# A change to a kernel

A Trainium2 kernel in Tile. Each change is traced through the code before it is run; then its result is given, and at the end why.

## The inputs

From the reference program:

~~~python
D_MODEL = 1024
BATCH = 1
SEQ = 512
DEPTH = 2
D_NSA = 512
D_LRU = 512
D_CONV = 512
D_MIX = D_NSA + D_LRU + D_CONV
HEAD_DIM = 64
N_HEADS = D_NSA // HEAD_DIM
N_KV = 2
N_REP = N_HEADS // N_KV
KV_W = N_KV * HEAD_DIM
L_CMP = 32
S_CMP = 16
CMP_HIDDEN = 256
L_SLC = 64
K_SEL = 16
WINDOW = 512
Q_BLOCK = 128
N_BRANCH = 3
ROPE_THETA = 10000.0
LRU_BLOCKS = 8
LRU_BLOCK_W = D_LRU // LRU_BLOCKS
LRU_CONV = 4
LRU_C = 8.0
CONV_K = 31
EPS = 1e-6
NEG = -1e30
FORCE = 1e4
COL_SIZES = (D_NSA, KV_W, KV_W, KV_W, KV_W, KV_W, KV_W, N_HEADS * N_BRANCH,
             D_NSA, D_LRU, D_LRU, D_CONV, D_CONV, D_CONV)
N_IN = D_NSA * 2 + KV_W * 6 + N_HEADS * N_BRANCH + D_LRU * 2 + D_CONV * 3
kernel_name = "hybrid_nsa_rglru_conformer_parallel"
_drawn_inputs = setup_inputs
def setup_inputs(seed: int = 0) -> dict:
    key = jax.random.key(seed)
    ks = jax.random.split(key, 24)
    f32 = jnp.float32
    nrm = lambda k, shape, s: jax.random.normal(k, shape, f32) * s
    u = jax.random.uniform(ks[13], (DEPTH, D_LRU), f32, 0.9, 0.999)
    sg = u ** (1.0 / LRU_C)
    lam = jnp.log(sg / (1.0 - sg))
    return {
        "x": jax.random.normal(ks[0], (BATCH, SEQ, D_MODEL), f32),
        "positions": jnp.broadcast_to(jnp.arange(SEQ, dtype=jnp.int32), (BATCH, SEQ)),
        "norm_g": 1.0 + nrm(ks[1], (DEPTH, D_MODEL), 0.02),
        "w_in": nrm(ks[2], (DEPTH, D_MODEL, N_IN), D_MODEL ** -0.5),
        "b_gate": nrm(ks[3], (DEPTH, N_HEADS * N_BRANCH), 0.02),
        "cmp_pos": nrm(ks[4], (DEPTH, 2, L_CMP, HEAD_DIM), 0.02),
        "cmp_w1": nrm(ks[5], (DEPTH, 2, L_CMP * HEAD_DIM, CMP_HIDDEN), (L_CMP * HEAD_DIM) ** -0.5),
        "cmp_w2": nrm(ks[6], (DEPTH, 2, CMP_HIDDEN, HEAD_DIM), CMP_HIDDEN ** -0.5),
        "lru_conv_w": nrm(ks[7], (DEPTH, LRU_CONV, D_LRU), LRU_CONV ** -0.5),
        "lru_conv_b": nrm(ks[8], (DEPTH, D_LRU), 0.02),
        "lru_w_a": nrm(ks[9], (DEPTH, LRU_BLOCKS, LRU_BLOCK_W, LRU_BLOCK_W), LRU_BLOCK_W ** -0.5),
        "lru_b_a": nrm(ks[10], (DEPTH, D_LRU), 0.02),
        "lru_w_i": nrm(ks[11], (DEPTH, LRU_BLOCKS, LRU_BLOCK_W, LRU_BLOCK_W), LRU_BLOCK_W ** -0.5),
        "lru_b_i": nrm(ks[12], (DEPTH, D_LRU), 0.02),
        "lru_lam": lam,
        "conv_dw_w": nrm(ks[14], (DEPTH, CONV_K, D_CONV), CONV_K ** -0.5),
        "conv_dw_b": nrm(ks[15], (DEPTH, D_CONV), 0.02),
        "conv_ln_g": 1.0 + nrm(ks[16], (DEPTH, D_CONV), 0.02),
        "conv_ln_b": nrm(ks[17], (DEPTH, D_CONV), 0.02),
        "conv_w_pw2": nrm(ks[18], (DEPTH, D_CONV, D_CONV), D_CONV ** -0.5),
        "w_out": nrm(ks[19], (DEPTH, D_MIX, D_MODEL), D_MIX ** -0.5),
        "final_g": 1.0 + nrm(ks[20], (D_MODEL,), 0.02),
    }
def setup_inputs(seed=0):
    import zlib
    import numpy as np
    out = dict(_drawn_inputs(seed))
    spreads = {}
    factors = {'norm_g': 4.4,
     'b_gate': 8.0,
     'cmp_pos': 8.0,
     'lru_b_a': 22.215,
     'lru_b_i': 8.0,
     'conv_dw_b': 4.775,
     'conv_ln_g': 8.0,
     'conv_ln_b': 8.0,
     'final_g': 8.762}
    for name, (base, spread) in spreads.items():
        noise = np.random.default_rng([zlib.crc32(name.encode()), seed]).standard_normal(out[name].shape)
        drawn = base * np.exp(spread * noise) if base else spread * noise
        out[name] = __import__('jax').numpy.asarray(drawn.astype(out[name].dtype))
    for name, factor in factors.items():
        out[name] = (out[name] * factor).astype(out[name].dtype)
    return out
~~~

## The kernel

This version passes the check below. Parts that the changes do not touch are left out, as marked.

~~~python
from contextlib import ExitStack
from types import SimpleNamespace
import concourse.bass as bass
import concourse.tile as tile
from concourse import mybir
from concourse._compat import with_exitstack
F32 = mybir.dt.float32
F32R = mybir.dt.float32r
BF16 = mybir.dt.bfloat16
I32 = mybir.dt.int32
AF = mybir.ActivationFunctionType
OP = mybir.AluOpType
AX = mybir.AxisListType
T = 512
DM = 1024
DEPTH = 2
NIN = 4376
EPS = 1e-6
BIG = 1e30
COL = dict(q=0, k_c=512, v_c=640, k_s=768, v_s=896, k_w=1024, v_w=1152, z_nsa=1304, u_lru=1816, z_lru=2328,
           glu_a=2840, glu_b=3352, z_conv=3864)
TWO_PI = 6.283185307179586
def split_two_pi():
    import numpy as np
    parts, rest = [], TWO_PI
    for _ in range(3):
        m = np.float32(rest)
        bits = np.array([m], np.float32).view(np.uint32) & np.uint32(0xFFFFF000)
        p = float(bits.view(np.float32)[0])
        parts.append(p)
        rest -= p
    return parts
LAST_ROWS = "s10 c s00 r30 s01 r20 d r10 t00 o0 t01 s11 v00 v01 r21 L N2 t10 W t11 r31 N3 o1 v10 v11 T2 r11 N1 r01 " \
            "T3 r00 N0 V2 T1 V3 T0 V1 V0"
START = "q3 c3 e3 p30 p31 q2 c2 w0 e2 t30 p20 t31 q1 p21 c1 w1 e1 t20 p10 t21 q0 p11 c0 w2 e0 t10 p00 t11 p01 t00 t01"
@with_exitstack
def tile_hybrid_trunk(ctx, tc, x_in, positions, norm_g, w_in, b_gate, cmp_pos, cmp_w1, cmp_w2, lru_conv_w,
                      lru_conv_b, lru_w_a, lru_b_a, lru_w_i, lru_b_i, lru_lam, conv_dw_w, conv_dw_b, conv_ln_g,
                      conv_ln_b, conv_w_pw2, w_out, final_g, inv_freq, out):
    nc = tc.nc
    ctx.enter_context(nc.allow_non_contiguous_dma(reason="small parameter vectors"))
    V, S, G, PE, SP = nc.vector, nc.scalar, nc.gpsimd, nc.tensor, nc.sync
    const = ctx.enter_context(tc.tile_pool(name="const", bufs=1))
    main = ctx.enter_context(tc.tile_pool(name="main", bufs=1))
    wpool = ctx.enter_context(tc.tile_pool(name="wpool", bufs=2))
    work = ctx.enter_context(tc.tile_pool(name="work", bufs=2))
    psum = ctx.enter_context(tc.tile_pool(name="psum", bufs=2, space=bass.MemoryType.PSUM))
    TAGS = dict(h=4, p=10, P=4, t=16)
    def big(name, dt=F32, tag="t"):
        return main.tile([128, 512], dt, name=name, tag=tag, bufs=TAGS[tag])
    def pair(name, dt=F32):
        return main.tile([128, 2, 512], dt, name=name, tag="p", bufs=TAGS["p"])
    def quad(name):
        return main.tile([128, 4, 512], F32R, name=name, tag="h", bufs=TAGS["h"])
    ident = const.tile([128, 128], F32, name="ident")
    identb = const.tile([128, 128], BF16, name="identb")
    zeros, one = (lambda z: (z[:, :192], z[0:1, 384:]))(big("zeros"))
    ones = const.tile([128, 1], F32, name="ones")
    mask = const.tile([128, 512], BF16, name="mask")
    maskb = mask[:, 384:]
    cmask = const.tile([128, 4, 32], BF16, name="cmask")
    seen = const.tile([128, 1], F32, name="seen")
# ... lines 63 to 65 left out
    power = const.tile([128, 1], F32, name="power")
# ... lines 67 to 76 left out
    fold = const.tile([124, 2, 32], F32, name="fold")
# ... lines 78 to 82 left out
    vcz = const.tile([128, 2, 2, 64], F32R, name="vcz")
    G.memset(vcz.bitcast(F32), 0.0)
    saved = [tc.dram_tile([128, 2, 512], F32, name=f"xs{t}") for t in range(4)]
    def load_x(l, X, order):
        for t in order:
            X[t] = pair(f"x{t}")
            SP.dma_start(out=X[t], in_=saved[t] if l else x_in[0, t * 128:(t + 1) * 128, :].rearrange(
                "p (a c) -> p a c", a=2))
        return X
    ctab = const.tile([128, 512], F32, name="ctab")
    stab = const.tile([128, 512], F32, name="stab")
    def rope_tables():
        c1, c2, c3 = split_two_pi()
        inv = const.tile([128, 2], F32, name="inv")
        SP.dma_start(out=inv, in_=inv_freq)
        pi = big("pi", I32)
        SP.dma_start(out=pi, in_=bass.AP(tensor=positions.tensor, offset=positions.offset, ap=[[0, 128], [1, 512]]))
        ang = big("ang")
        V.tensor_copy(ang, pi)
        V.tensor_scalar(ang, ang, inv[:, 0:1], None, op0=OP.mult)
        ki = big("ki", I32)
        V.tensor_scalar(ki, ang, 1.0 / TWO_PI, None, op0=OP.mult)
        kf = big("kf")
        V.tensor_copy(kf, ki)
        khi = big("khi", I32)
        V.tensor_scalar(khi, ki, 12, 12, op0=OP.arith_shift_right, op1=OP.arith_shift_left)
        kh = big("kh")
        V.tensor_copy(kh, khi)
        kl = big("kl")
        V.tensor_tensor(kl, kf, kh, op=OP.subtract)
        for c in (c1, c2, c3):
            for k in (kh, kl):
                V.scalar_tensor_tensor(ang, k, -c, ang, op0=OP.mult, op1=OP.add)
        V.tensor_scalar(ang, ang, 3.1415925, -3.1415925, op0=OP.min, op1=OP.max)
        S.activation(stab, ang, AF.Sin)
        V.tensor_scalar(stab, stab, inv[:, 1:2], None, op0=OP.mult)
        S.activation(ctab, ang, AF.Sin, scale=0.5)
        V.tensor_tensor(ctab, ctab, ctab, op=OP.mult)
        V.tensor_scalar(ctab, ctab, -2.0, 1.0, op0=OP.mult, op1=OP.add)
    def cast(out, in_):
        S.copy(out, in_)
    def lower(out, in_, hi, eng=None):
        (eng or V).tensor_tensor(out, in_, hi.bitcast(F32), op=OP.subtract)
    def raw_tile():
        return wpool.tile([128, 2048], F32, name="raw", tag="raw", bufs=2)
    def w_cols(l, *cols, rows=(0, 8)):
        k0, nk = rows
        n = sum(c[1] for c in cols)
        r = raw_tile()[:, :nk * n].rearrange("p (k c) -> p k c", k=nk)
        o = 0
        for c, m in cols:
            SP.dma_start(out=r[:, :, o:o + m],
                         in_=w_in[l, k0 * 128:(k0 + nk) * 128, c:c + m].rearrange("(k p) c -> p k c", p=128))
            o += m
        return r
    def w_tiles(l, name):
        for a in range(2):
            r = w_cols(l, (COL[name] + a * 256, 256))
            for i in range(2):
                yield w_pair(r, i * 128)
    def w_split(src, into=None):
        if into:
            hi, lo = into
        else:
            hi = wpool.tile([128, 1024], F32R, name="whi", tag="whi", bufs=3)
            lo = wpool.tile([128, 1024], F32R, name="wlo", tag="wlo", bufs=3)
            hi, lo = (w.rearrange("p (k c) -> p k c", k=src.shape[1]) for w in (hi, lo))
        cast(hi, src)
        lower(lo, src, hi)
        return hi, lo
    def w_pair(r, c0):
        parts = w_split(r[:, :, c0:c0 + 128])
        return [[part[:, k, :] for k in range(8)] for part in parts]
    turn = [0]
    def acc(wide=False):
        turn[0] += 1
        if wide and turn[0] % 2:
            return psum.tile([128, 512], F32, name="acc", tag="ps", bufs=3)
        return psum.tile([128, 512], F32, name="acc", tag="acc", bufs=2)
    def proj(Hh, Hl, w):
        p = acc(True)
        hi, lo = w
        n = 0
        for k in range(8):
            for w, h in ((hi, Hh), (hi, Hl), (lo, Hh)):
                PE.matmul(p, w[k], h[k], start=n == 0, stop=n == 23)
                n += 1
        return p
    def root_seed(y, v4):
        s = work.tile([128, 2], F32, name="nw", tag="nw", bufs=4)
        G.tensor_tensor(y, v4, power, op=OP.pow)
        V.tensor_scalar(s[:, 0:1], v4, -1.0, None, op0=OP.mult)
        return s
    def root_step(y, s):
        V.scalar_tensor_tensor(s[:, 1:2], y, s[:, 0:1], y, op0=OP.mult, op1=OP.mult)
        V.scalar_tensor_tensor(y, s[:, 1:2], 3.0, y, op0=OP.add, op1=OP.mult)
    def rsqrt(y, v4):
        root_step(y, root_seed(y, v4))
    def rms_norm(x, gb, name, last=False):
        y = pair(name)
        ss = work.tile([128, 4], F32, name="ss", tag="ss", bufs=4)
# ... lines 184 to 196 left out
    def load_g(ap):
        g = pair("g")
        SP.dma_start(out=g, in_=bass.AP(tensor=ap.tensor, offset=ap.offset, ap=[[0, 128], [512, 2], [1, 512]]))
        return g
    def opening(l, X):
# ... lines 202 to 204 left out
        WV, wv, hs, ss, sd = [None] * 8, [], {}, {}, {}
        def load_wv(*rows):
            wv.append(w_cols(l, (COL["v_s"], 128), (COL["v_w"], 152), rows=rows))
        def load_bg():
            o.bg = work.tile([128, 24], F32, name="bg", tag="bg", bufs=1)
            SP.dma_start(out=o.bg, in_=bass.AP(tensor=b_gate.tensor, offset=b_gate[l].offset, ap=[[0, 128], [1, 24]]))
        def loads():
            load_wv(0, 6)
            load_wv(6, 2)
            o.gb = load_g(norm_g[l])
            load_bg()
        def turned(t, n):
            p = psum.tile([128, 4, 128], F32, name="pt", tag="tr", bufs=2)
            for k in range(4):
                PE.transpose(p[:, k, :], hs[t][:, n, k * 128:(k + 1) * 128], ident)
            sl = slice(t * 128, (t + 1) * 128)
            o.last = [S.copy(H2[0][n][:, :, sl], p),
                      V.tensor_tensor(H2[1][n][:, :, sl], p, H2[0][n][:, :, sl].bitcast(F32), op=OP.subtract)]
        def value_weights(j):
            n = 3 if j < 2 else 2
            src = wv[j][:, :n] if len(wv) == 3 else wv[j // 2][:, 3 * j % 6:3 * j % 6 + n, :]
            hi, lo = (main.tile([128, 4 if j == 2 else 2, 512], F32R, name="wv",
                                tag=(f"kh{j}", f"kl{j}")[w] if j < 2 else f"qs{w}", bufs=1) for w in range(2))
            hi, lo = (w.rearrange("p a b -> p (a b)")[:, :n * 280].rearrange("p (k c) -> p k c", k=n) for w in (hi, lo))
            cast(hi, src)
            lower(lo, src, hi)
            WV[3 * j:3 * j + n] = [(hi[:, k], lo[:, k]) for k in range(n)]
        def norm(t):
            SP.dma_start(out=saved[t], in_=X[t])
            hs[t] = rms_norm(X[t], o.gb, "hnat", t == 0)
        def values(t):
            p = acc()
            sl = slice(t * 128, (t + 1) * 128)
            m = 0
            for k in range(8):
                for w, h in ((WV[k][0], o.Hh), (WV[k][0], o.Hl), (WV[k][1], o.Hh)):
                    PE.matmul(p[:, 0:280], h[k][:, sl], w, start=m == 0, stop=m == 23)
                    m += 1
            v = main.tile([128, 4, 2, 64], F32R, name="vv", tag="vv", bufs=4)
            pv = p[:, 0:256].rearrange("p (b d) -> p b d", b=4)
            S.copy(v[:, :, 0, :], pv)
            V.tensor_tensor(v[:, :, 1, :], pv, v[:, :, 0, :].bitcast(F32), op=OP.subtract)
            o.VV[t] = v
            gt = main.tile([128, 24], F32, name="gt", tag="gt", bufs=4)
            V.tensor_tensor(gt, p[:, 256:280], o.bg, op=OP.add)
            S.activation(gt, gt, AF.Tanh, scale=0.5)
            V.tensor_scalar(gt, gt, 0.5, 0.5, op0=OP.mult, op1=OP.add)
            o.GT[t] = gt
        def turned_tile(t):
            for n in range(2):
                turned(t, n)
        def weights():
            for j in range(3):
                value_weights(j)
# ... lines 259 to 270 left out
        gp = [psum.tile([128, 512], F32, name="acc", tag="ps", bufs=3) for n in range(2)]
        for n in range(2):
            PE.matmul(gp[n], one, grow[:, n * 512:(n + 1) * 512], start=True, stop=True)
        def squares(t):
            hs[t] = pair("hnat")
            ss[t] = work.tile([128, 4], F32, name="ss", tag="ss", bufs=4)
            S.activation(hs[t], X[t], AF.Square, accum_out=ss[t][:, 0:1])
        def seed(t):
            V.tensor_scalar(ss[t][:, 3:4], ss[t][:, 0:1], 4.0 / DM, 4.0 * EPS, op0=OP.mult, op1=OP.add)
            sd[t] = root_seed(ss[t][:, 2:3], ss[t][:, 3:4])
        def product(t, n):
            V.scalar_tensor_tensor(hs[t][:, n], X[t][:, n], ss[t][:, 2:3], gp[n], op0=OP.mult, op1=OP.mult)
        steps = dict(q=squares, c=seed, e=lambda t: root_step(ss[t][:, 2:3], sd[t]), p=product, t=turned, w=value_weights)
        with tc.manual_schedule(engines={mybir.EngineType.Activation, mybir.EngineType.DVE}):
            for step in START.split():
                steps[step[0]](*map(int, step[1:]))
        for t in (3, 2, 1, 0):
            values(t)
        return o
    def layer(l, X, o):
        Hh, Hl, VV, GT = o.Hh, o.Hl, o.VV, o.GT
        def chan(name, src2d, n):
            t = main.tile([128, 4, n], F32, name=name, tag=name, bufs=1)
            nat = big("nat")
            SP.dma_start(out=nat[:n], in_=src2d)
            p = psum.tile([128, 4, 32], F32, name="pt", tag="tr", bufs=2)
            for ct in range(4):
                PE.transpose(p[:, ct, :n], nat[:n, ct * 128:(ct + 1) * 128], ident[:n, :n])
            V.tensor_copy(t, p[:, :, :n])
            return t
        dww = chan("dww", conv_dw_w[l], 31)
        V.tensor_scalar(dww, dww, 0.5, None, op0=OP.mult)
        prm = main.tile([128, 4, 16], F32, name="prm", tag="prm", bufs=1)
        nat = big("nat")
        for i, a in enumerate((conv_dw_b, conv_ln_g, conv_ln_b, lru_conv_b, lru_b_a, lru_b_i, lru_lam)):
            SP.dma_start(out=nat[i:i + 1], in_=a[l:l + 1, :])
        SP.dma_start(out=nat[7:11], in_=lru_conv_w[l])
        pp = psum.tile([128, 4, 32], F32, name="pt", tag="tr", bufs=2)
        for ct in range(4):
            PE.transpose(pp[:, ct, :11], nat[:11, ct * 128:(ct + 1) * 128], ident[:11, :11])
        V.tensor_copy(prm[:, :, :11], pp[:, :, :11])
        DWB, LNG, LNB, LCB, LBA, LBI, LAM, LCW, CA, CN, HBA, HBI = 0, 1, 2, 3, 4, 5, 6, 7, 11, 12, 13, 14
        sp = work.tile([128, 4, 6], F32, name="sp", tag="sp", bufs=1)
        lam = prm[:, :, LAM]
        V.tensor_scalar(sp[:, :, 0], lam, -1.0, None, op0=OP.mult)
        V.tensor_tensor(sp[:, :, 1], lam, sp[:, :, 0], op=OP.min)
        S.activation(sp[:, :, 1], sp[:, :, 1], AF.Exp)
        V.tensor_scalar(sp[:, :, 2], sp[:, :, 1], 2.0, None, op0=OP.add)
        V.reciprocal(sp[:, :, 2], sp[:, :, 2])
        V.tensor_tensor(sp[:, :, 1], sp[:, :, 1], sp[:, :, 2], op=OP.mult)
        V.tensor_tensor(sp[:, :, 2], sp[:, :, 1], sp[:, :, 1], op=OP.mult)
        V.tensor_scalar(sp[:, :, 3], sp[:, :, 2], 1.0 / 17, None, op0=OP.mult)
        for c in (15, 13, 11, 9, 7, 5, 3):
            V.scalar_tensor_tensor(sp[:, :, 3], sp[:, :, 3], 1.0 / c, sp[:, :, 2], op0=OP.add, op1=OP.mult)
        V.scalar_tensor_tensor(sp[:, :, 3], sp[:, :, 3], 1.0, sp[:, :, 1], op0=OP.add, op1=OP.mult)
        V.tensor_scalar(sp[:, :, 4], sp[:, :, 0], 0.0, None, op0=OP.max)
        V.scalar_tensor_tensor(sp[:, :, 5], sp[:, :, 3], 2.0, sp[:, :, 4], op0=OP.mult, op1=OP.add)
        V.tensor_scalar(prm[:, :, CA], sp[:, :, 5], -4.0, None, op0=OP.mult)
        V.tensor_scalar(prm[:, :, CN], sp[:, :, 5], 4.0, None, op0=OP.mult)
        SG, CONV, KV, KH, KL, XC, R, IG, HL, QS, ZN, ML32, ZC, NT, SW, ML, MC = ([] for _ in range(17))
        MN = {}
        wab = []
        def conv_taps(ct, taps):
            u, a = CONV[ct]
            for j in taps:
                s = 30 - j
                V.scalar_tensor_tensor(a[:, s:], u[:, :T - s], dww[:, ct, j:j + 1], a[:, s:], op0=OP.mult, op1=OP.add)
        def halves(p, u, us, scale):
            S.activation(u, p, AF.Copy, scale=scale)
            for b in range(4):
                c = b ^ 1
                S.copy(us[b * 32:b * 32 + 32], u[c * 32:c * 32 + 32])
            V.tensor_tensor(u, u, ctab, op=OP.mult)
        def rope_pair(r, scale):
            u, us = pair("ru"), pair("rs")
            for i in range(2):
                halves(proj(Hh, Hl, w_pair(r, i * 128)), u[:, i], us[:, i], scale)
            V.tensor_tensor(us, us, stab.unsqueeze(1).to_broadcast([128, 2, 512]), op=OP.mult)
            V.tensor_tensor(u, u, us, op=OP.add)
            return u, us
        def split_pair(u, us):
            cast(us.bitcast(F32R), u)
            V.tensor_tensor(u.bitcast(F32R), u, us, op=OP.subtract)
            return us, u
        def out_weights(kt0, n, pairs=False):
            r = raw_tile().rearrange("p (k c) -> p k c", k=4)
            SP.dma_start(out=r, in_=w_out[l, kt0 * 128:(kt0 + 4) * 128, n * 512:(n + 1) * 512]
                         .rearrange("(k p) c -> p k c", p=128))
            W = []
            for k in (0, 2):
                hi, lo = w_split(r[:, k:k + 2], [pair("ow", F32R) for _ in range(2)] if pairs and k else None)
                W += [(hi[:, i], lo[:, i]) for i in range(2)]
            return W
        def out_rows(X, t, n, W, M):
            p = acc()
            mh, ml = M
            m = 0
            for k in range(4):
                for w, h in ((W[k][0], mh), (W[k][0], ml), (W[k][1], mh)):
                    PE.matmul(p, h[:, k], w, start=m == 0, stop=m == 11)
                    m += 1
            V.tensor_tensor(X[t][:, n], X[t][:, n], p, op=OP.add)
        def out_proj(X, kt0, M):
            for n in range(2):
                W = out_weights(kt0, n)
                for t in (3, 2, 1, 0):
                    out_rows(X, t, n, W, [m[:, :, t * 128:(t + 1) * 128] for m in M])
        KC = main.tile([128, 2, 2, 32], F32R, name="kc", tag="kc", bufs=1)
        KCH, KCL = KC[:, 0], KC[:, 1]
        def do_glu():
            wb, wa = w_tiles(l, "glu_b"), w_tiles(l, "glu_a")
            for c0 in range(0, 4, 2):
                for ct in (c0, c0 + 1):
                    p = proj(Hh, Hl, next(wb))
                    sg = big(f"sg{ct}")
                    S.activation(sg, p, AF.Tanh, scale=0.5)
                    SG.append(sg)
                for ct in (c0, c0 + 1):
                    p = proj(Hh, Hl, next(wa))
                    u = SG[ct]
                    V.scalar_tensor_tensor(u, u, 1.0, p, op0=OP.add, op1=OP.mult)
                    a = big(f"cv{ct}")
                    S.activation(a, u, AF.Identity, scale=dww[:, ct, 30:31], bias=prm[:, ct, DWB:DWB + 1])
                    CONV.append((u, a))
        KR, QR = [], []
        def do_k():
            KR.append(rope_pair(w_cols(l, (COL["k_s"], 128), (COL["k_w"], 128)), 1.0))
        def do_ks():
            hi, lo = split_pair(*KR[0])
            KH[:] = [main.tile([128, 2, 512], F32R, name=f"KH{g}", tag=f"kh{g}", bufs=1) for g in range(2)]
            KL[:] = [main.tile([128, 2, 512], F32R, name=f"KL{g}", tag=f"kl{g}", bufs=1) for g in range(2)]
            for g in range(2):
                for o in range(2):
                    SP.dma_start(out=KH[g][o * 64:o * 64 + 64].bitcast(F32), in_=hi[g * 64:g * 64 + 64])
                    SP.dma_start(out=KL[g][o * 64:o * 64 + 64].bitcast(F32), in_=lo[g * 64:g * 64 + 64])
        def do_kv():
            r = w_cols(l, (COL["k_c"], 256))
            for c in range(2):
# ... lines 409 to 411 left out
                if c == 0:
# ... lines 413 to 415 left out
                    V.tensor_tensor(dv, *(x.rearrange("p (m s) -> p m s", s=2) for x in (u, us)), op=OP.add)
                else:
                    S.copy(dv, p.rearrange("p (m s) -> p m s", s=2))
                KV.append(d)
        def do_lru_w():
            wab[:] = [big(f"wab{i}").rearrange("p (c j) -> p c j", c=4) for i in range(2)]
            for i, w in enumerate((lru_w_a, lru_w_i)):
                G.memset(wab[i], 0.0)
                for s in range(2):
                    SP.dma_start(out=wab[i][s * 64:s * 64 + 64, :, s * 64:s * 64 + 64],
                                 in_=w[l].rearrange("(c s) i j -> s i c j", s=2)[s])
        def u_lru(ct, w):
            p = proj(Hh, Hl, w)
            u = big("lu")
            S.copy(u, p)
            xc = big(f"xc{ct}")
            S.activation(xc, p, AF.Identity, scale=prm[:, ct, LCW + 3:LCW + 4], bias=prm[:, ct, LCB:LCB + 1])
            for j in range(3):
                s = 3 - j
                V.scalar_tensor_tensor(xc[:, s:], u[:, :T - s], prm[:, ct, LCW + j:LCW + j + 1], xc[:, s:],
                                       op0=OP.mult, op1=OP.add)
            XC.append(xc)
        def do_q():
            QS[:] = [main.tile([128, 4, 512], F32R, name=f"QS{o}", tag=f"qs{o}", bufs=1) for o in range(2)]
            for a in range(2):
                QR.append(rope_pair(w_cols(l, (COL["q"] + a * 256, 256)), -0.125))
        def do_qs(a):
            hi, lo = split_pair(*QR[a])
            for o in range(2):
                for part, half in ((hi, o), (lo, 1 - o)):
                    SP.dma_start(out=QS[o][half * 64:half * 64 + 64, a * 2:a * 2 + 2].bitcast(F32),
                                 in_=part[o * 64:o * 64 + 64])
        RP, GP = [], []
        def gate(ct):
            if ct == 0:
                V.tensor_scalar(prm[:, :, HBA:HBA + 2], prm[:, :, LBA:LBA + 2], 0.5, None, op0=OP.mult)
            if ct % 2 == 0:
                RP.append(pair("rr"))
                GP.append(pair("rg"))
            r, ig = RP[-1][:, ct % 2], GP[-1][:, ct % 2]
            p = acc()
            PE.matmul(p, wab[0][:, ct, :], XC[ct], start=True, stop=True)
            S.activation(r, p, AF.Tanh, scale=0.5, bias=prm[:, ct, HBA:HBA + 1])
            p = acc()
            PE.matmul(p, wab[1][:, ct, :], XC[ct], start=True, stop=True)
            S.activation(ig, p, AF.Tanh, scale=0.5, bias=prm[:, ct, HBI:HBI + 1])
            V.scalar_tensor_tensor(ig, ig, 1.0, XC[ct], op0=OP.add, op1=OP.mult)
# ... lines 463 to 466 left out
            V.scalar_tensor_tensor(r, sq, 1.0, r, op0=OP.add, op1=OP.mult)
            R.append(r)
            IG.append(ig)
        def do_scan():
            for ct in range(4):
                V.scalar_tensor_tensor(IG[ct], IG[ct], 0.5, R[ct], op0=OP.mult, op1=OP.mult)
                V.tensor_tensor_scan(XC[ct], XC[ct], IG[ct], 0.0, op0=OP.mult, op1=OP.add)
                HL.append(XC[ct])
        def z_nsa():
            for ct, w in enumerate(w_tiles(l, "z_nsa")):
                p = proj(Hh, Hl, w)
                if ct % 2 == 0:
                    ZN.append(pair("zn"))
                z = ZN[-1][:, ct % 2]
                S.activation(z, p, AF.Tanh, scale=0.5)
                V.scalar_tensor_tensor(z, z, 1.0, p, op0=OP.add, op1=OP.mult)
                yield
        def do_u_lru():
            for ct, w in enumerate(w_tiles(l, "u_lru")):
                u_lru(ct, w)
                if ct >= 2:
                    gate(ct - 2)
            for ct in range(4 - 2, 4):
                gate(ct)
            with tc.manual_schedule(engines={mybir.EngineType.Activation}):
                for rp in RP:
                    S.activation(rp, rp, AF.Sqrt)
        def z_lru():
            for ct, w in enumerate(w_tiles(l, "z_lru")):
                p = proj(Hh, Hl, w)
                z = big("z")
                S.activation(z, p, AF.Tanh, scale=0.5)
                V.scalar_tensor_tensor(z, z, 1.0, p, op0=OP.add, op1=OP.mult)
                V.scalar_tensor_tensor(HL[ct], z, 0.5, HL[ct], op0=OP.mult, op1=OP.mult)
                ML32.append(HL[ct])
                yield
        def do_z_conv():
            for ct, w in enumerate(w_tiles(l, "z_conv")):
                p = proj(Hh, Hl, w)
                z = big("zc")
                S.activation(z, p, AF.Tanh, scale=0.5)
                V.scalar_tensor_tensor(z, z, 1.0, p, op0=OP.add, op1=OP.mult)
                ZC.append(z)
        CMP = {}
        def do_prep(c):
            pos = work.tile([16, 128], F32, name="pos", tag="oe", bufs=1)
            SP.dma_start(out=pos, in_=cmp_pos[l, c].rearrange("(j s) d -> j (s d)", s=2))
            pt = psum.tile([128, 16], F32, name="pt", tag="tr", bufs=2)
            PE.transpose(pt, pos, ident[:16, :16])
            posT = work.tile([128, 16], F32, name="posT", tag="posT", bufs=1)
# ... lines 517 to 522 left out
            for hf in range(2):
# ... lines 524 to 528 left out
                M = pair("cMs", F32R).rearrange("p a b -> p (a b)")[:, :992].rearrange("p (j n) -> p j n", j=8)
# ... lines 530 to 532 left out
        def do_main(c, between):
# ... lines 534 to 536 left out
            ph = psum.tile([128, 256], F32, name="pt", tag="tr", bufs=2)
            for hf in range(2):
# ... lines 539 to 542 left out
                M = CMP[c, hf]
                for a in range(2):
                    hi, lo = w_split(r[:, 4 * a:4 * a + 4, :])
                    for k in range(4):
                        j = 4 * a + k
                        for w in (hi, lo):
                            PE.matmul(ph[:124], M[:, j], w[:, k], start=hf == 0 and j == 0 and w is hi,
                                      stop=hf == 1 and j == 7 and w is lo)
            hs = big("hs")[:124, :256]
            S.copy(hs, ph[:124])
            ph = psum.tile([128, 2, 64], F32, name="pt", tag="tr", bufs=2)
            for a in range(2):
                PE.matmul(ph[:, a], hs[:, a * 128:a * 128 + 128], fold.rearrange("p g n -> p (g n)"), start=True,
                          stop=True)
            hid = work.tile([128, 2, 64], F32, name="hid", tag="m")
            S.activation(hid, ph, AF.Tanh, scale=0.5)
            V.scalar_tensor_tensor(hid, hid, 1.0, ph, op0=OP.add, op1=OP.mult)
            if c == 0:
                pk = psum.tile([128, 2, 32], F32, name="pt", tag="tr", bufs=2)
                for a in range(2):
                    PE.matmul(pk.rearrange("p g n -> p (g n)"), w2[:, a].rearrange("p o d -> p (o d)"), hid[:, a, :],
                              start=a == 0, stop=a == 1)
                S.activation(KCH, pk, AF.Copy, scale=0.5)
                V.scalar_tensor_tensor(KCL, pk, 0.5, KCH.bitcast(F32), op0=OP.mult, op1=OP.subtract)
            else:
                pk = psum.tile([64, 64], F32, name="pt", tag="tr", bufs=2)
                for a in range(2):
                    PE.matmul(pk, hid[:, a, :], w2[:, a, 0, :], start=a == 0, stop=a == 1)
                for g in range(2):
                    b = slice(g * 32, g * 32 + 32)
# ... lines 573 to 576 left out
        def do_conv():
            for ct in range(4):
                conv_taps(ct, range(30))
        def do_ml():
            ML[:] = [quad("mlh"), quad("mll")]
            for ct in range(4):
                cast(ML[0][:, ct], ML32[ct])
                lower(ML[1][:, ct], ML32[ct], ML[0][:, ct])
        def do_ln():
            for t in range(4):
                p = psum.tile([128, 512], F32, name="pt", tag="tr", bufs=2)
                for ct in range(4):
                    PE.transpose(p[:, ct * 128:(ct + 1) * 128], CONV[ct][1][:, t * 128:(t + 1) * 128], ident)
                st = work.tile([128, 6], F32, name="st", tag="st")
                mv = work.tile([128, 4], F32, name="mv", tag="mv")
                V.bn_stats(st, p)
                V.bn_aggr(mv[:, 0:2], st)
                V.tensor_scalar(mv[:, 1:2], mv[:, 1:2], 4.0, 4.0 * EPS, op0=OP.mult, op1=OP.add)
                rsqrt(mv[:, 2:3], mv[:, 1:2])
                nt = big("nt")
                V.scalar_tensor_tensor(mv[:, 3:4], mv[:, 0:1], -1.0, mv[:, 2:3], op0=OP.mult, op1=OP.mult)
                S.activation(nt, p, AF.Identity, scale=mv[:, 2:3], bias=mv[:, 3:4])
                NT.append(nt)
            SWP = [[pair(f"sw{w}", F32R) for _ in range(2)] for w in range(2)]
            SW[:] = [[SWP[w][ct // 2][:, ct % 2] for w in range(2)] for ct in range(4)]
            for ct in range(4):
                p = psum.tile([128, 512], F32, name="pt", tag="tr", bufs=2)
                for t in range(4):
                    PE.transpose(p[:, t * 128:(t + 1) * 128], NT[t][:, ct * 128:(ct + 1) * 128], ident)
                y = big("y")
                s = big("s")
                S.activation(y, p, AF.Identity, scale=prm[:, ct, LNG:LNG + 1], bias=prm[:, ct, LNB:LNB + 1])
                S.activation(s, y, AF.Tanh, scale=0.5)
                V.scalar_tensor_tensor(s, s, 1.0, y, op0=OP.add, op1=OP.mult)
                cast(SW[ct][0], s)
                lower(SW[ct][1], s, SW[ct][0])
        def do_pw2():
            MC[:] = [quad("mch"), quad("mcl")]
            pw = None
            for ct in range(4):
                if ct % 2 == 0:
                    pw = [None] * 4
                    for a in range(2):
                        pwa = big("pwr").rearrange("p (k c) -> p k c", k=2)
                        SP.dma_start(out=pwa, in_=conv_w_pw2[l, a * 256:(a + 1) * 256, ct * 128:ct * 128 + 256]
                                     .rearrange("(k p) c -> p k c", p=128))
                        hi, lo = w_split(pwa, [big("pw", F32R).rearrange("p (k c) -> p k c", k=2) for _ in range(2)])
                        for k in range(2):
                            pw[a * 2 + k] = (hi[:, k], lo[:, k])
                p = acc()
                cs = slice((ct % 2) * 128, (ct % 2) * 128 + 128)
                m = 0
                for k in range(4):
                    for w, h in ((pw[k][0], SW[k][0]), (pw[k][0], SW[k][1]), (pw[k][1], SW[k][0])):
                        PE.matmul(p, w[:, cs], h, start=m == 0, stop=m == 11)
                        m += 1
                V.scalar_tensor_tensor(ZC[ct], ZC[ct], 0.25, p, op0=OP.mult, op1=OP.mult)
                cast(MC[0][:, ct], ZC[ct])
                lower(MC[1][:, ct], ZC[ct], MC[0][:, ct])
        def do_attn():
            GA = [GT[i].rearrange("p (h b) -> p h b", b=3) for i in range(4)]
            def compressed_weights(i):
                gates = GA[i]
                qs = slice(i * 128, (i + 1) * 128)
                pc = psum.tile([128, 4, 2, 2, 32], F32, name="pt", tag="tr", bufs=2)
                for h in range(8):
                    r, g = h % 4, h // 4
                    PE.matmul(pc[:, r, g], QS[h % 2][:, h // 2, qs], KC[:, :, g, :], start=h == 0, stop=False)
                pc = pc.rearrange("p r g w n -> p (r g) w n")
                PE.matmul(pc[:, :, 0, :], identb, cmask[:, i, :].unsqueeze(1).to_broadcast([128, 8, 32]), start=False,
                          stop=True)
                cs = work.tile([128, 8, 32], F32, name="cs", tag="cp")
                S.copy(cs, pc[:, :, 1, :])
                V.tensor_tensor(cs, pc[:, :, 0, :], cs, op=OP.add)
                sm = work.tile([128, 3, 8], F32, name="sm", tag="sm", bufs=4)
                V.tensor_reduce(sm[:, 0, :], cs, axis=AX.X, op=OP.min)
                cp = work.tile([128, 8, 32], F32, name="cp", tag="cp")
                G.tensor_tensor(cs, cs, sm[:, 0, :].unsqueeze(2).to_broadcast([128, 8, 32]), op=OP.subtract)
                S.activation(cp, cs, AF.Exp, scale=-1.0)
                V.tensor_reduce(sm[:, 1, :], cp, axis=AX.X, op=OP.add)
                V.reciprocal(sm[:, 2, :], sm[:, 1, :])
                rg = sm[:, 2, :].rearrange("p (r g) -> p r g", g=2)
                V.tensor_tensor(rg, rg, gates[:, :, 0].rearrange("p (g r) -> p r g", g=2), op=OP.mult)
                if i == 0:
                    V.tensor_scalar(sm[:, 2, :], sm[:, 2, :], seen, None, op0=OP.mult)
                V.tensor_tensor(cp, cp, sm[:, 2, :].unsqueeze(2).to_broadcast([128, 8, 32]), op=OP.mult)
                return cp
            def turned_compressed(cp):
                pt = psum.tile([128, 2, 128], F32, name="pt", tag="tr", bufs=2)
                for a in range(2):
                    PE.transpose(pt[:, a, :], cp[:, 4 * a:4 * a + 4, :].rearrange("p h n -> p (h n)"), ident)
                CT = big("ct", F32R).rearrange("p (a s q) -> p a s q", a=2, s=2)
                ch = work.tile([128, 2, 128], F32R, name="ch", tag="m")
                dn, up = slice(0, 64), slice(64, 128)
                S.copy(CT[dn, :, 0], pt[dn])
                S.copy(ch[up], pt[up])
                S.copy(CT[dn, :, 1], pt[up])
                V.tensor_tensor(CT[up, :, 0], pt[dn], CT[dn, :, 0].bitcast(F32), op=OP.subtract)
                V.tensor_tensor(CT[up, :, 1], pt[up], ch[up].bitcast(F32), op=OP.subtract)
                return CT
            def weights_of(i, h0, nh, b):
                L, g = (i + 1) * 128, h0 // 4
                qs = slice(i * 128, (i + 1) * 128)
                ps = psum.tile([128, 512], F32, name="ps", tag="ps", bufs=3)
                sc = ps[:, :nh * L].rearrange("p (r k) -> p r k", r=nh)
                for r in range(nh):
                    q = QS[(h0 + r) % 2][:, (h0 + r) // 2, qs]
                    PE.matmul(sc[:, r, :], q, KH[g][:, b, :L], start=r == 0, stop=False)
                    PE.matmul(sc[:, r, :], q, KL[g][:, b, :L], start=False, stop=i > 0 and r == nh - 1)
                hm = work.tile([128, 3, 4], F32, name="hm", tag="hm", bufs=8)
                P = big("P", tag="P")
                if i == 0:
                    PE.matmul(sc, identb, maskb.unsqueeze(1).to_broadcast([128, nh, 128]), start=False, stop=True)
                    V.tensor_reduce(hm[:, 0, :nh], sc, axis=AX.X, op=OP.min)
                for r in range(nh):
                    p = P[:, r * L:(r + 1) * L]
                    if i:
                        V.tensor_tensor_reduce(p, sc[:, r, :], mask[:, 512 - L:], 1.0, BIG, OP.add, OP.min,
                                               hm[:, 0, r:r + 1])
                    S.activation(p, p if i else sc[:, r, :], AF.Exp, scale=-1.0, bias=hm[:, 0, r:r + 1],
                                 accum_out=hm[:, 1, r:r + 1])
                V.reciprocal(hm[:, 2, :nh], hm[:, 1, :nh])
                for r in range(nh):
                    G.tensor_scalar(P[:, r * L:(r + 1) * L], P[:, r * L:(r + 1) * L], hm[:, 2, r:r + 1],
                                    GA[i][:, h0 + r, 1 + b:2 + b], op0=OP.mult, op1=OP.mult)
                return P
            def turned_weights(i, P, nh, dst):
                pt = psum.tile([128, 4, 128], F32, name="pt", tag="tr", bufs=2)
                for kb in range(nh * (i + 1)):
                    PE.transpose(pt[:, kb, :], P[:, kb * 128:(kb + 1) * 128], ident)
                src = pt[:, :nh * (i + 1), :].rearrange("p (r k) q -> p k r q", r=nh)
                S.copy(dst[0], src)
                V.tensor_tensor(dst[1], src, dst[0].bitcast(F32), op=OP.subtract)
            def new_po(g, CT):
                po = psum.tile([128, 512], F32, name="po", tag="po", bufs=1)
                PE.matmul(po, vcz[:, g].rearrange("p o d -> p (o d)"), CT.rearrange("p a s q -> p (a s q)"),
                          start=True, stop=False)
                return po
            def values(po, i, g, b, PT, last):
                for kb in range(i + 1):
                    v = VV[kb][:, 2 * b + g].rearrange("p o d -> p (o d)")
                    for w in range(2):
                        PE.matmul(po, v, PT[w][:, kb].rearrange("p r q -> p (r q)"), start=False,
                                  stop=last and kb == i and w == 1)
            def merged(po, i, g):
                qs = slice(i * 128, (i + 1) * 128)
                po4 = po.rearrange("p (a s q) -> p a s q", a=2, s=2)
                oe = work.tile([128, 2, 128], F32, name="oe", tag="oe", bufs=1)
                m = work.tile([128, 2, 128], F32, name="m", tag="m")
                for s in range(2):
                    mine, other = (slice(x * 64, x * 64 + 64) for x in (s, 1 - s))
                    S.copy(oe[mine], po4[other, :, s, :])
                    V.tensor_tensor(m[mine], po4[mine, :, s, :], oe[mine], op=OP.add)
                V.scalar_tensor_tensor(m, m, 0.5, ZN[g][:, :, qs], op0=OP.mult, op1=OP.mult)
                mh, ml = [w[:, 2 * g:2 * g + 2, :] for w in MN[i]]
                S.copy(mh, m)
                V.tensor_tensor(ml, m, mh.bitcast(F32), op=OP.subtract)
            for i in range(4):
                MN[i] = [None, None]
            def new_mn(i):
                MN[i][:] = [big(f"mn{w}", F32R).rearrange("p (k q) -> p k q", k=4) for w in range(2)]
            for i in (2, 3, 1):
                CT = turned_compressed(compressed_weights(i))
                new_mn(i)
                nh = {1: 2, 2: 1, 3: 1}[i]
                for g in range(2):
                    po = new_po(g, CT)
                    for v0 in range(0, 4, 2):
                        for b in range(2):
                            PT = [pair("pt", F32R).rearrange("p a (k r q) -> p (a k) r q", k=2, r=2) for _ in range(2)]
                            for r0 in range(0, 2, nh):
                                P = weights_of(i, 4 * g + v0 + r0, nh, b)
                                turned_weights(i, P, nh, [PT[w][:, :i + 1, r0:r0 + nh, :] for w in range(2)])
                            values(po[:, v0 * 128:(v0 + 2) * 128], i, g, b, PT, v0 == 2 and b == 1)
                    merged(po, i, g)
            def last_rows(X):
                new_mn(0)
                nxt = opening(l + 1, X) if l + 1 < DEPTH else None
                with tc.manual_schedule(engines={mybir.EngineType.PE}):
                    W, PTS, Ps, PO = {}, {}, {}, {}
                    def soft(g, b):
                        Ps[g, b] = weights_of(0, 4 * g, 4, b)
                    def turn(g, b):
                        PTS[g, b] = [big("pt", F32R).rearrange("p (k r q) -> p k r q", k=1, r=4) for _ in range(2)]
                        turned_weights(0, Ps[g, b], 4, PTS[g, b])
                    def comp():
                        PO["c"] = compressed_weights(0)
                    def turn_comp():
                        PO["c"] = turned_compressed(PO["c"])
                    def open_po(g):
                        PO[g] = new_po(g, PO["c"])
                    def vals(g, b):
                        values(PO[g], 0, g, b, PTS[g, b], b == 1)
                        if b == 1:
                            merged(PO[g], 0, g)
                    def rows(t, n):
                        if n not in W:
                            W[n] = out_weights(0, n, n == 1)
                        out_rows(X, t, n, W[n], MN[t])
                    steps = dict(s=soft, t=turn, c=comp, d=turn_comp, o=open_po, v=vals, r=rows)
                    if nxt:
                        steps |= nxt.steps
                    for step in LAST_ROWS.split():
                        if step[0] in steps:
                            steps[step[0]](*map(int, step[1:]))
                return nxt
            return last_rows
        if l == 0:
            rope_tables()
        do_glu()
        do_q()
        do_kv()
        do_lru_w()
        do_qs(0)
        do_k()
        do_qs(1)
        do_prep(0)
        do_ks()
        do_u_lru()
        do_prep(1)
        do_main(0, z_nsa())
        do_scan()
        do_main(1, z_lru())
        do_ml()
        do_conv()
        X = load_x(l, [None] * 4, range(4))
        do_z_conv()
        do_ln()
        out_proj(X, 4, ML)
        do_pw2()
        last_rows = do_attn()
        out_proj(X, 8, MC)
        return X, last_rows(X)
    X = [None] * 4
    o = opening(0, X)
    for l in range(DEPTH):
        X, o = layer(l, X, o)
    gb = load_g(final_g)
    for t in (2, 3, 1, 0):
        o = rms_norm(X[t], gb, "o", t == 0)
        for c in ((0, 1), (1, 2)) if t == 0 else ((0, 2),):
            SP.dma_start(out=out[0, t * 128:(t + 1) * 128, c[0] * 512:c[1] * 512].rearrange("p (a c) -> p a c", c=512),
                         in_=o[:, c[0]:c[1]])
_INS = ["x", "positions", "norm_g", "w_in", "b_gate", "cmp_pos", "cmp_w1", "cmp_w2", "lru_conv_w", "lru_conv_b",
        "lru_w_a", "lru_b_a", "lru_w_i", "lru_b_i", "lru_lam", "conv_dw_w", "conv_dw_b", "conv_ln_g", "conv_ln_b",
        "conv_w_pw2", "w_out", "final_g"]
def kernel(**inputs):
    import numpy as np
    import concourse.bacc as bacc
    from concourse.bass_utils import run_bass_kernel_spmd
    nc = bacc.Bacc("TRN2", target_bir_lowering=False, num_devices=1)
    arrays, args = {}, []
    for name in _INS:
        a = np.ascontiguousarray(inputs[name])
        arrays[f"in_{name}_dram"] = a
        args.append(nc.dram_tensor(f"in_{name}_dram", a.shape, mybir.dt.from_np(a.dtype), kind="ExternalInput").ap())
    freq = (10000.0 ** (-np.arange(0, 64, 2, dtype=np.float64) / 64)).astype(np.float32)
    sign = np.repeat(np.array([-1, 1, -1, 1], np.float32), 32)
    arrays["inv_freq_dram"] = np.stack([np.tile(freq, 4), sign], axis=1).copy()
    args.append(nc.dram_tensor("inv_freq_dram", (128, 2), F32, kind="ExternalInput").ap())
    args.append(nc.dram_tensor("out_0_dram", (1, T, DM), F32, kind="ExternalOutput").ap())
    with tile.TileContext(nc) as tc:
        tile_hybrid_trunk(tc, *args)
    r = run_bass_kernel_spmd(nc, [arrays], core_ids=[0])
    return r.results[0]["out_0_dram"]
~~~

## The check

Each version is built for the chip and then run in the instruction-level simulator with its race detector on. The run must end, and the outputs must be finite and agree with the reference within bounds. A version can fail by a data race, a semaphore race, a deadlock, NaN or inf, wrong values, a read of memory that it has not written, or a refusal by the build. The simulator fills memory that was never written with NaN and refuses most reads of bytes that still belong to an earlier tile. Tile gives a tile its slot at its first write; tiles of one tag take their slots in the order in which the code first writes them, while other ready work may be reordered; a deadlock over slots is found when the kernel is built.

## Change 1, to the kernel above

~~~diff
--- before.py
+++ after.py
@@ -1,4 +1,5 @@
 from contextlib import ExitStack
+from itertools import chain
 from types import SimpleNamespace
 import concourse.bass as bass
 import concourse.tile as tile
@@ -30,8 +31,10 @@
         parts.append(p)
         rest -= p
     return parts
-LAST_ROWS = "s10 c s00 r30 s01 r20 d r10 t00 o0 t01 s11 v00 v01 r21 L N2 t10 W t11 r31 N3 o1 v10 v11 T2 r11 N1 r01 " \
-            "T3 r00 N0 V2 T1 V3 T0 V1 V0"
+ROWS = "r20 r30 L r21 N2 W r31 N3 r10"
+AHEAD = 3
+FILL = {2: 2.5, 3: 2.5, 1: 5, 0: 9}
+LAST = "T2 r11 N1 v T3 r01 r00 N0 V2 T1 V3 T0 V1 V0"
 START = "q3 c3 e3 p30 p31 q2 c2 w0 e2 t30 p20 t31 q1 p21 c1 w1 e1 t20 p10 t21 q0 p11 c0 w2 e0 t10 p00 t11 p01 t00 t01"
 @with_exitstack
 def tile_hybrid_trunk(ctx, tc, x_in, positions, norm_g, w_in, b_gate, cmp_pos, cmp_w1, cmp_w2, lru_conv_w,
@@ -369,12 +372,15 @@
                 for w, h in ((W[k][0], mh), (W[k][0], ml), (W[k][1], mh)):
                     PE.matmul(p, h[:, k], w, start=m == 0, stop=m == 11)
                     m += 1
+                    if m < 12:
+                        yield
             V.tensor_tensor(X[t][:, n], X[t][:, n], p, op=OP.add)
+            yield
         def out_proj(X, kt0, M):
             for n in range(2):
                 W = out_weights(kt0, n)
                 for t in (3, 2, 1, 0):
-                    out_rows(X, t, n, W, [m[:, :, t * 128:(t + 1) * 128] for m in M])
+                    yield from out_rows(X, t, n, W, [m[:, :, t * 128:(t + 1) * 128] for m in M])
         KC = main.tile([128, 2, 2, 32], F32R, name="kc", tag="kc", bufs=1)
         KCH, KCL = KC[:, 0], KC[:, 1]
         def do_glu():
@@ -633,7 +639,8 @@
                 V.scalar_tensor_tensor(ZC[ct], ZC[ct], 0.25, p, op0=OP.mult, op1=OP.mult)
                 cast(MC[0][:, ct], ZC[ct])
                 lower(MC[1][:, ct], ZC[ct], MC[0][:, ct])
-        def do_attn():
+                yield
+        def do_attn(X):
             GA = [GT[i].rearrange("p (h b) -> p h b", b=3) for i in range(4)]
             def compressed_weights(i):
                 gates = GA[i]
@@ -735,52 +742,77 @@
                 MN[i] = [None, None]
             def new_mn(i):
                 MN[i][:] = [big(f"mn{w}", F32R).rearrange("p (k q) -> p k q", k=4) for w in range(2)]
-            for i in (2, 3, 1):
-                CT = turned_compressed(compressed_weights(i))
-                new_mn(i)
-                nh = {1: 2, 2: 1, 3: 1}[i]
-                for g in range(2):
-                    po = new_po(g, CT)
-                    for v0 in range(0, 4, 2):
-                        for b in range(2):
-                            PT = [pair("pt", F32R).rearrange("p a (k r q) -> p (a k) r q", k=2, r=2) for _ in range(2)]
-                            for r0 in range(0, 2, nh):
-                                P = weights_of(i, 4 * g + v0 + r0, nh, b)
-                                turned_weights(i, P, nh, [PT[w][:, :i + 1, r0:r0 + nh, :] for w in range(2)])
-                            values(po[:, v0 * 128:(v0 + 2) * 128], i, g, b, PT, v0 == 2 and b == 1)
-                    merged(po, i, g)
-            def last_rows(X):
-                new_mn(0)
+            nh = {0: 4, 1: 2, 2: 1, 3: 1}
+            Ps, PTS, CP, CT, PO, W, waiting = {}, {}, {}, {}, {}, {}, []
+            def soft(i, g, v0, b, r0):
+                Ps[i, g, v0, b, r0] = weights_of(i, 4 * g + v0 + r0, nh[i], b)
+            def turn(i, g, v0, b, r0):
+                if r0 == 0:
+                    if i == 0:
+                        PTS[i, g, v0, b] = [big("pt", F32R).rearrange("p (k r q) -> p k r q", k=1, r=4)
+                                            for _ in range(2)]
+                    else:
+                        PTS[i, g, v0, b] = [pair("pt", F32R).rearrange("p a (k r q) -> p (a k) r q", k=2, r=2)
+                                            for _ in range(2)]
+                    waiting.append((i, g, v0, b))
+                PT = PTS[i, g, v0, b]
+                turned_weights(i, Ps[i, g, v0, b, r0], nh[i], [w[:, :i + 1, r0:r0 + nh[i], :] for w in PT])
+            def vals():
+                i, g, v0, b = waiting.pop(0)
+                n = max(nh[i], 2)
+                if v0 == b == 0:
+                    PO[g] = new_po(g, CT[i])
+                last = v0 + n == 4 and b == 1
+                values(PO[g][:, v0 * 128:(v0 + n) * 128], i, g, b, PTS[i, g, v0, b], last)
+                if last:
+                    merged(PO[g], i, g)
+            def rows(t, n):
+                if n not in W:
+                    W[n] = out_weights(0, n, n == 1)
+                return out_rows(X, t, n, W[n], MN[t])
+            def steps(work):
+                for step in work.split():
+                    if step == "v":
+                        vals()
+                    elif step[0] == "r":
+                        yield from rows(*map(int, step[1:]))
+                    elif nxt:
+                        nxt.steps[step[0]](*map(int, step[1:]))
+            U = [(i, g, v0, b, r0) for i in (2, 3, 1, 0) for g in range(2) for v0 in range(0, 4, max(nh[i], 2))
+                 for b in range(2) for r0 in range(0, max(nh[i], 2), nh[i])]
+            begin = {i: [u[0] for u in U].index(i) for i in range(4)}
+            with tc.manual_schedule(engines={mybir.EngineType.PE}):
+                pw2 = do_pw2()
+                CP[2] = compressed_weights(2)
+                for k in range(AHEAD):
+                    soft(*U[k])
+                    next(pw2)
+                CT[2] = turned_compressed(CP[2])
+                for _ in pw2:
+                    pass
+                new_mn(2)
                 nxt = opening(l + 1, X) if l + 1 < DEPTH else None
-                with tc.manual_schedule(engines={mybir.EngineType.PE}):
-                    W, PTS, Ps, PO = {}, {}, {}, {}
-                    def soft(g, b):
-                        Ps[g, b] = weights_of(0, 4 * g, 4, b)
-                    def turn(g, b):
-                        PTS[g, b] = [big("pt", F32R).rearrange("p (k r q) -> p k r q", k=1, r=4) for _ in range(2)]
-                        turned_weights(0, Ps[g, b], 4, PTS[g, b])
-                    def comp():
-                        PO["c"] = compressed_weights(0)
-                    def turn_comp():
-                        PO["c"] = turned_compressed(PO["c"])
-                    def open_po(g):
-                        PO[g] = new_po(g, PO["c"])
-                    def vals(g, b):
-                        values(PO[g], 0, g, b, PTS[g, b], b == 1)
-                        if b == 1:
-                            merged(PO[g], 0, g)
-                    def rows(t, n):
-                        if n not in W:
-                            W[n] = out_weights(0, n, n == 1)
-                        out_rows(X, t, n, W[n], MN[t])
-                    steps = dict(s=soft, t=turn, c=comp, d=turn_comp, o=open_po, v=vals, r=rows)
-                    if nxt:
-                        steps |= nxt.steps
-                    for step in LAST_ROWS.split():
-                        if step[0] in steps:
-                            steps[step[0]](*map(int, step[1:]))
-                return nxt
-            return last_rows
+                filling = chain(out_proj(X, 8, MC), steps(ROWS))
+                due = 0
+                for k, u in enumerate(U):
+                    if k + AHEAD < len(U):
+                        soft(*U[k + AHEAD])
+                    for i in (3, 1, 0):
+                        if k == begin[i] - 6:
+                            CP[i] = compressed_weights(i)
+                        if k == begin[i] - 3:
+                            CT[i] = turned_compressed(CP[i])
+                            new_mn(i)
+                    turn(*u)
+                    due += FILL[u[0]]
+                    while due >= 1:
+                        next(filling, None)
+                        due -= 1
+                    if u[4] + nh[u[0]] >= 2 and len(waiting) > 1:
+                        vals()
+                for _ in chain(filling, steps(LAST)):
+                    pass
+            return nxt
         if l == 0:
             rope_tables()
         do_glu()
@@ -802,11 +834,9 @@
         X = load_x(l, [None] * 4, range(4))
         do_z_conv()
         do_ln()
-        out_proj(X, 4, ML)
-        do_pw2()
-        last_rows = do_attn()
-        out_proj(X, 8, MC)
-        return X, last_rows(X)
+        for _ in out_proj(X, 4, ML):
+            pass
+        return X, do_attn(X)
     X = [None] * 4
     o = opening(0, X)
     for l in range(DEPTH):
~~~

### Trace

1. The diff, hunk by hunk.
- Import of `chain`. `LAST_ROWS` becomes `ROWS`, `AHEAD = 3`, `FILL` and `LAST`.
- `out_rows` and `out_proj` become generators (tag `acc`, tiles `X`).
- `do_pw2` yields once per `ct`.
- `do_attn(X)` runs all of attention as a software pipeline under a manual PE schedule. It touches tags `ps` (3), `tr` (2), `po` (1), `acc` (2), `P` (4), `p` (10), `t` (16) and `raw` (2), and it mixes in output rows and the next layer's opening steps.
- The end of `layer` drains `out_proj(X, 4, ML)` and returns `do_attn(X)`.

2. Are the generators all consumed? `for _ in out_proj(X, 4, ML): pass` drains the first. `pw2` gets three `next` calls, then `for _ in pw2`. `filling` is drained by `chain(filling, steps(LAST))`. `steps(work)` reads `nxt` as a closure variable, which is assigned before `filling` is built. `nxt` is None in the last layer, where `elif nxt` skips the letters. Nothing is lost.

3. Units in `U`: `nh = {0: 4, 1: 2, 2: 1, 3: 1}`.
- i=2: 2 (g) × 2 (v0) × 2 (b) × 2 (r0) = 16, k = 0..15.
- i=3: 16, k = 16..31.
- i=1: v0 in (0, 2), r0 = 0 only, 8 units, k = 32..39.
- i=0: v0 = 0 only, 4 units, k = 40..43.

`begin` is therefore {2: 0, 3: 16, 1: 32, 0: 40}. `CP[0]` is made at k=34 and `CT[0]` at k=37.

4. Does `P` fit in 4 slots? At trip k, `soft(*U[k + AHEAD])` comes before `turn(*u)`, so units k..k+3 are live: four tiles. P[k-1] was last read by `turn` at k-1, earlier in PE order. This fits. The three `ps` banks hold scores that ACT and DVE drain without needing a later matmul, so soft(k+3) reuses the bank of soft(k) safely. PSUM totals 3+2+2+1 = 8 banks, as before.

5. `po` has one slot. `vals` opens a new `po` when `v0 == b == 0`, and the previous group's `merged` was written in an earlier `vals`. Each pop follows the order of `waiting`, so `CT[i]` exists: at k=41 unit 40 is popped, after `CT[0]` at k=37. This is in order.

6. Where do the fill items fall? `out_rows` yields after matmuls 1..11 and once after the add: 12 items a row. `out_proj(X, 8, MC)` has 8 rows, items 1..96. `ROWS` gives r20 as items 97..108 and r30 as 109..120. Item 121 first runs `L`, then r21's first matmul.

`due` totals: 16×2.5 = 40 after k=15, 80 after k=31, 120 after k=39. At k=40, `FILL[0]` = 9 adds items 121..129. So `L` and r21's first nine matmuls are written in trip k=40, ahead of that trip's `vals()`.

7. Does r20 read `MN[2]` after it is made? Its last `merged` comes at the pop of unit 15's group, by about k=17. r20 starts at item 97, in trip k=35. `MN[3]` is complete by about k=33 and r30 starts at k=37. Both are safe.

8. What holds tag `p` (`p=10`, `pair`) in trip k=40 of layer 0?
- `x0`..`x3`: 4, all still to be updated by later rows.
- `zn`: 2, since `ZN[g][:, :, qs]` is read by `merged(po, 0, g)` for both g, still ahead.
- `pt` of unit 39 (i=1, `pair("pt", F32R)` twice): 2. At k=39 `waiting` held units 38 and 39 and popped 38; unit 39 is popped only at the end of k=40.
- `sw` pairs are gone after `pw2`; unit 40's `pt` are `big`, tag `t`.

That is 8. Then `L`: the printed `loads()` does `o.gb = load_g(norm_g[l])`, and `load_g` takes `pair("g")`: 9. The step table that binds `L` is left out, but `loads` is the only printed function that fits. `gb` lives on until the norms N2..N0.

9. r21 is the first row with n=1, so `out_weights(0, n, n == 1)` takes `[pair("ow", F32R) for _ in range(2)]` for k=2. `cast(hi, src)` writes the first, the tenth slot. `lower(lo, src, hi)` writes the second, an eleventh tile, which must wait for a release.

10. Can anything release a slot in time? X[2] is freed by N2 at the earliest, after r21. `zn` and unit 39's `pt` need `vals` matmuls. The nearest is `vals()` for unit 39, after item 129. Item 129 is r21's matmul index 8: indices 6, 7, 8 are k=2 with `(W[2][0], mh)`, `(W[2][0], ml)`, `(W[2][1], mh)`. Index 8 reads `lo`, the tile without a slot.

PE order is fixed by `tc.manual_schedule(engines={mybir.EngineType.PE})`, so unit 39's value matmuls stand behind index 8. Index 8 waits for `lo`, `lo` waits for a slot, and the slot waits for matmuls behind index 8. The cycle closes.

11. Could slot order escape it? Tiles of one tag are first written in code order: `g`, then `ow` hi, then `ow` lo. `g` cannot be pushed behind `ow`. The old string had r21 before `L`, after attention's `pair("pt")` tiles were finished.

12. `raw` (2 slots): `L` takes both through `load_wv(0, 6)` and `load_wv(6, 2)`, and r21's `raw_tile()` then needs one. It is freed by `value_weights` casts in step `W`, written later. Those are on ACT and DVE, which are not manually ordered here, and write `kh`, `kl` and `qs` slots whose last readers (soft of unit 43, issued at k=40) precede r21 on PE. Ready work may move ahead, so this wait can be met; it is tight but no cycle by itself.

13. Weighing: races are unlikely because Tile places the waits, and the values keep the same sums. The certain fault is the `p` tag, 11 live tiles for 10 slots in layer 0 at trip k=40, with the release behind a PE matmul that needs the eleventh. The build should find this slot deadlock before any run. The remaining doubt is the unseen binding of `L` and the margin of a single matmul.

Verdict before the run: it deadlocks (chance of passing: 8 in 100).

### Result

The version deadlocked.

~~~text
DeadlockException: Deadlock detected!
Tile raw_4206 (needed by I-4207, InstDMACopy from kernel.py::137) is waiting for a slot of tag 'raw' (without tag= or offset=, a tile's tag is its name) of pool 'wpool' (bufs=2); all of that tag's slots are held by raw_3679, raw_4142.
Tile ow_3686 (needed by I-3688, InstTensorTensor from kernel.py::128) is waiting for a slot of tag 'p' of pool 'main' (bufs=10); all of that tag's slots are held by g_3675, ow_3685, pt_3619, pt_3620, x0_1864, x1_1866, x2_1868, x3_1870, zn_1354, zn_1445.
Tile whi_4144 (needed by I-4146, InstTensorCopy from kernel.py::126) is waiting for a slot of tag 'whi' (without tag= or offset=, a tile's tag is its name) of pool 'wpool' (bufs=3); all of that tag's slots are held by whi_3443, whi_3447, whi_3681.
If the tiles on a line above must be live at the same time, raise bufs= for their tag or give some of them another tag.
  line 868, in kernel: with tile.TileContext(nc) as tc:
~~~

## Trying a fix

Steps 8 to 10 found this. The ten `p` holders are `g_3675`, `ow_3685`, `pt_3619`, `pt_3620`, the four `x` tiles and two `zn` tiles; `ow_3686` is the eleventh. The `raw_4206` and `whi_4144` lines follow from it. Unit 39's `vals()` must precede the filling.

~~~diff
--- before.py
+++ after.py
@@ -805,10 +805,10 @@
                             new_mn(i)
                     turn(*u)
+                    if u[4] + nh[u[0]] >= 2 and len(waiting) > 1:
+                        vals()
                     due += FILL[u[0]]
                     while due >= 1:
                         next(filling, None)
                         due -= 1
-                    if u[4] + nh[u[0]] >= 2 and len(waiting) > 1:
-                        vals()
                 for _ in chain(filling, steps(LAST)):
                     pass
~~~

At k=40 unit 39 is popped before `L` and r21, so tag `p` holds 4 `x`, 2 `zn`, `g` and 2 `ow`: nine. N2 brings it to ten, and N3 finds x2 free, likely as in the old order. Tag `t` needs about 14 of 16. `CT[0]` from k=37 precedes unit 40's pop at k=41. The remaining risk is the `raw` wait in step 12, or a later fault that the first one hid. Chance of passing: 86 in 100.

The patched version passed the check.

The run confirms that popping unit 39 ahead of the filling removes the slot cycle; the patched version was not run on a chip. The patch cures the fault and keeps the interleaving. In every trip that pops a unit, the filler matmuls that stood between `turn(*u)` and `vals()` now come after `vals()`. The code shows another place, untested: with `FILL[0]` at 8, trip k=40 would stop before the matmul that reads `lo`.

## Why change 1 failed

The deciding rule: under `tc.manual_schedule(engines={mybir.EngineType.PE})` a matmul that waits for a slot holds back every matmul written behind it, so those that release the slot must be written ahead. It comes from the code's `bufs=10` for tag `p` and the fixed PE order. Before the change, all attention matmuls of i=1, with their `pair("pt")` tiles, were written ahead of `last_rows`, where `L` and r21 stood.

On a chip. The build stops while the instructions are being ordered, so no program exists and nothing reaches a chip.

The trace in hindsight. Steps 8 to 10 decided it, and they hold. Step 8 rested on a left-out line, the binding of `L` to `loads`; `g_3675` among the holders supports that reading. The one-matmul margin of step 13 holds: items 121 to 129 are matmul indices 0 to 8, and index 8 reads `lo`. Step 12's tight `raw` wait is no separate fault: the message shows `raw` held by tiles numbered after `g_3675`, and the patched version passes with the same two slots.

To carry over. When fill work is interleaved by a running count into a pipeline with a fixed PE order, count the live tiles of each tag at the trip where a filler allocates. Then check that the matmuls that release a slot are not written behind the one that needs it.
